# Final per-layer-embedding gate projection recast as a seven-product block scheme, with its evacuation, sigmoid and output stores regrouped

A Trainium2 kernel in raw Bass, reviewed for correctness before it was run.

## The reference

~~~python
import math
import jax
import jax.numpy as jnp
from jax import lax
import numpy as np
D_MODEL = 1024
BATCH = 1
SEQ = 256
DEPTH = 1
PLE_DIM = 256
EPS = 1e-6
GDN_HEADS = 8
GDN_DK = 128
GDN_DV = 128
GDN_CONV = 4
GDN_CHUNK = 64
GDN_QK = GDN_HEADS * GDN_DK
GDN_V = GDN_HEADS * GDN_DV
FOX_HEADS = 16
FOX_HD = 64
FOX_W = FOX_HEADS * FOX_HD
FOX_QBLOCK = 128
N_EXPERTS = 64
TOP_K = 8
D_EXPERT = 256
D_SHARED = 256
ROUTED_SCALE = 2.5
MOE_TOKEN_BLOCK = 128
IN_SPLITS = (2 * GDN_QK + GDN_V, GDN_V, GDN_HEADS, GDN_HEADS, 3 * FOX_W, FOX_HEADS, 2 * D_MODEL)
D_IN = 2 * GDN_QK + 2 * GDN_V + 2 * GDN_HEADS + 3 * FOX_W + FOX_HEADS + 2 * D_MODEL
kernel_name = 'hybrid_gdn_fox_moe_block'
def rms_norm(x, gain):
    xf = x.astype(jnp.float32)
    y = xf * lax.rsqrt(jnp.mean(xf * xf, axis=-1, keepdims=True) + EPS)
    return (y * gain.astype(jnp.float32)).astype(x.dtype)
def l2_norm(x):
    xf = x.astype(jnp.float32)
    return xf * lax.rsqrt(jnp.sum(xf * xf, axis=-1, keepdims=True) + EPS)
def split_cols(t, sizes):
    out, off = [], 0
    for n in sizes:
        out.append(t[..., off:off + n])
        off += n
    return out
def causal_depthwise_conv(x, w):
    c = x.shape[-1]
    return lax.conv_general_dilated(
        x, w[:, None, :].astype(x.dtype), window_strides=(1,), padding=[(GDN_CONV - 1, 0)],
        dimension_numbers=('NWC', 'WIO', 'NWC'), feature_group_count=c)
def gated_delta_rule(q, k, v, log_alpha, beta):
    f32 = jnp.float32
    B, S, H, DK = q.shape
    DV = v.shape[-1]
    C = GDN_CHUNK
    N = S // C
    def chunks(t):
        t = t.astype(f32).reshape((B, N, C, H) + t.shape[3:])
        return jnp.moveaxis(t, 3, 1)
    q = chunks(q) * (DK ** -0.5)
    k = chunks(k)
    v = chunks(v)
    beta = chunks(beta)
    g = jnp.cumsum(chunks(log_alpha), axis=-1)
    causal = jnp.tril(jnp.ones((C, C), bool))
    strict = jnp.tril(jnp.ones((C, C), bool), -1)
    decay = jnp.exp(jnp.where(causal, g[..., :, None] - g[..., None, :], -jnp.inf))
    kk = jnp.einsum('bhnid,bhnjd->bhnij', k, k)
    lower = jnp.where(strict, beta[..., :, None] * kk * decay, 0.0)
    a_mat = lower + jnp.eye(C, dtype=f32)
    rhs = jnp.concatenate([v * beta[..., None], k * (beta * jnp.exp(g))[..., None]], axis=-1)
    sol = lax.linalg.triangular_solve(a_mat, rhs, left_side=True, lower=True, unit_diagonal=True)
    u, w = sol[..., :DV], sol[..., DV:]
    qk = jnp.where(causal, jnp.einsum('bhnid,bhnjd->bhnij', q, k) * decay, 0.0)
    g_last = g[..., -1]
    k_tail = k * jnp.exp(g_last[..., None] - g)[..., None]
    q_g = q * jnp.exp(g)[..., None]
    xs = tuple(jnp.moveaxis(t, 2, 0) for t in (q_g, qk, u, w, k_tail, g_last))
    def step(state, inp):
        q_c, qk_c, u_c, w_c, kt_c, gl_c = inp
        v_new = u_c - jnp.einsum('bhck,bhkv->bhcv', w_c, state)
        o_c = jnp.einsum('bhck,bhkv->bhcv', q_c, state) + jnp.einsum('bhij,bhjv->bhiv', qk_c, v_new)
        state = state * jnp.exp(gl_c)[..., None, None] + jnp.einsum('bhck,bhcv->bhkv', kt_c, v_new)
        return state, o_c
    s0 = jnp.zeros((B, H, DK, DV), f32)
    _, o = lax.scan(step, s0, xs)
    o = jnp.moveaxis(o, 0, 2)
    return jnp.moveaxis(o, 1, 3).reshape(B, S, H, DV)
def forgetting_attention(q, k, v, log_f):
    f32 = jnp.float32
    B, S, H, D = q.shape
    c = jnp.moveaxis(jnp.cumsum(log_f.astype(f32), axis=1), 1, 2)
    scale = D ** -0.5
    outs = []
    for blk in range(S // FOX_QBLOCK):
        q0, q1 = blk * FOX_QBLOCK, (blk + 1) * FOX_QBLOCK
        s = jnp.einsum('bqhd,bkhd->bhqk', q[:, q0:q1], k[:, :q1], preferred_element_type=f32) * scale
        s = s + c[:, :, q0:q1, None] - c[:, :, None, :q1]
        mask = (q0 + jnp.arange(FOX_QBLOCK))[:, None] >= jnp.arange(q1)[None, :]
        probs = jax.nn.softmax(jnp.where(mask, s, -jnp.inf), axis=-1)
        outs.append(jnp.einsum('bhqk,bkhd->bqhd', probs.astype(v.dtype), v[:, :q1]))
    return jnp.concatenate(outs, axis=1)
def routed_moe(hn, w_router, router_bias, we_gate, we_up, we_down, ws_gate, ws_up, ws_down):
    f32 = jnp.float32
    B, S, D = hn.shape
    t = hn.reshape(B * S, D)
    scores = jax.nn.sigmoid(jnp.dot(t, w_router, preferred_element_type=f32))
    _, idx = lax.top_k(scores + router_bias.astype(f32), TOP_K)
    sel = jnp.take_along_axis(scores, idx, axis=-1)
    wts = sel / jnp.sum(sel, axis=-1, keepdims=True) * ROUTED_SCALE
    gates = jnp.einsum('tk,tke->te', wts, jax.nn.one_hot(idx, N_EXPERTS, dtype=f32))
    nb = t.shape[0] // MOE_TOKEN_BLOCK
    def block(args):
        tb, gb = args
        a = jnp.einsum('td,edf->tef', tb, we_gate)
        b = jnp.einsum('td,edf->tef', tb, we_up)
        hid = jax.nn.silu(a) * b * gb[..., None].astype(tb.dtype)
        return jnp.einsum('tef,efd->td', hid, we_down)
    routed = lax.map(block, (t.reshape(nb, MOE_TOKEN_BLOCK, D), gates.reshape(nb, MOE_TOKEN_BLOCK, N_EXPERTS)))
    routed = routed.reshape(B, S, D)
    shared = jnp.einsum('bsf,fd->bsd', jax.nn.silu(jnp.einsum('bsd,df->bsf', hn, ws_gate)) * jnp.einsum('bsd,df->bsf', hn, ws_up), ws_down)
    return routed + shared
def setup_inputs(seed: int = 0) -> dict:
    key = jax.random.key(seed)
    ks = jax.random.split(key, 32)
    f32 = jnp.float32
    L = DEPTH
    def nrm(k, shape, fan_in):
        return jax.random.normal(k, shape, f32) * (fan_in ** -0.5)
    def gain(k, shape):
        return 1.0 + 0.05 * jax.random.normal(k, shape, f32)
    dt = jnp.exp(jax.random.uniform(ks[5], (L, GDN_HEADS), f32, math.log(1e-3), math.log(0.1)))
    return {
        'x': jax.random.normal(ks[0], (BATCH, SEQ, D_MODEL), f32),
        'p': jax.random.normal(ks[1], (DEPTH, BATCH, SEQ, PLE_DIM), f32),
        'norm_mix': gain(ks[2], (L, D_MODEL)),
        'w_in': nrm(ks[3], (L, D_MODEL, D_IN), D_MODEL),
        'conv_w': nrm(ks[4], (L, GDN_CONV, 2 * GDN_QK + GDN_V), GDN_CONV),
        'a_log': jnp.log(jax.random.uniform(ks[6], (L, GDN_HEADS), f32, 1.0, 16.0)),
        'dt_bias': dt + jnp.log(-jnp.expm1(-dt)),
        'gdn_norm': gain(ks[7], (L, GDN_DV)),
        'fox_f_bias': 3.0 + 0.5 * jax.random.normal(ks[8], (L, FOX_HEADS), f32),
        'q_norm': gain(ks[9], (L, FOX_HD)),
        'k_norm': gain(ks[10], (L, FOX_HD)),
        'w_branch_gdn': nrm(ks[11], (L, GDN_V, D_MODEL), GDN_V),
        'w_branch_fox': nrm(ks[12], (L, FOX_W, D_MODEL), FOX_W),
        'w_out': nrm(ks[13], (L, D_MODEL, D_MODEL), D_MODEL),
        'norm_ffn': gain(ks[14], (L, D_MODEL)),
        'w_router': nrm(ks[15], (L, D_MODEL, N_EXPERTS), D_MODEL),
        'router_bias': 0.01 * jax.random.normal(ks[16], (L, N_EXPERTS), f32),
        'we_gate': nrm(ks[17], (L, N_EXPERTS, D_MODEL, D_EXPERT), D_MODEL),
        'we_up': nrm(ks[18], (L, N_EXPERTS, D_MODEL, D_EXPERT), D_MODEL),
        'we_down': nrm(ks[19], (L, N_EXPERTS, D_EXPERT, D_MODEL), D_EXPERT),
        'ws_gate': nrm(ks[20], (L, D_MODEL, D_SHARED), D_MODEL),
        'ws_up': nrm(ks[21], (L, D_MODEL, D_SHARED), D_MODEL),
        'ws_down': nrm(ks[22], (L, D_SHARED, D_MODEL), D_SHARED),
        'w_ple': nrm(ks[23], (L, PLE_DIM, D_MODEL), PLE_DIM),
        'ple_norm': gain(ks[24], (L, D_MODEL)),
        'ple_gate_norm': gain(ks[25], (L, D_MODEL)),
        'w_ple_gate': nrm(ks[26], (L, D_MODEL, D_MODEL), D_MODEL),
    }
def reference(x, p, norm_mix, w_in, conv_w, a_log, dt_bias, gdn_norm, fox_f_bias, q_norm, k_norm,
              w_branch_gdn, w_branch_fox, w_out, norm_ffn, w_router, router_bias,
              we_gate, we_up, we_down, ws_gate, ws_up, ws_down,
              w_ple, ple_norm, ple_gate_norm, w_ple_gate):
    f32 = jnp.float32
    B, S, _ = x.shape
    h = x
    for i in range(DEPTH):
        xn = rms_norm(h, norm_mix[i])
        proj = jnp.einsum('bsd,de->bse', xn, w_in[i])
        gdn_qkv, gdn_z, gdn_a, gdn_b, fox_qkv, fox_f, merge = split_cols(proj, IN_SPLITS)
        qkv = jax.nn.silu(causal_depthwise_conv(gdn_qkv, conv_w[i]))
        q_a = l2_norm(qkv[..., :GDN_QK].reshape(B, S, GDN_HEADS, GDN_DK))
        k_a = l2_norm(qkv[..., GDN_QK:2 * GDN_QK].reshape(B, S, GDN_HEADS, GDN_DK))
        v_a = qkv[..., 2 * GDN_QK:].reshape(B, S, GDN_HEADS, GDN_DV)
        log_alpha = -jnp.exp(a_log[i].astype(f32)) * jax.nn.softplus(gdn_a.astype(f32) + dt_bias[i].astype(f32))
        beta = jax.nn.sigmoid(gdn_b.astype(f32))
        o_a = gated_delta_rule(q_a, k_a, v_a, log_alpha, beta)
        o_a = rms_norm(o_a, gdn_norm[i]) * jax.nn.silu(gdn_z.reshape(B, S, GDN_HEADS, GDN_DV).astype(f32))
        y_a = jnp.einsum('bse,ed->bsd', o_a.reshape(B, S, GDN_V).astype(h.dtype), w_branch_gdn[i])
        q_f = rms_norm(fox_qkv[..., :FOX_W].reshape(B, S, FOX_HEADS, FOX_HD), q_norm[i])
        k_f = rms_norm(fox_qkv[..., FOX_W:2 * FOX_W].reshape(B, S, FOX_HEADS, FOX_HD), k_norm[i])
        v_f = fox_qkv[..., 2 * FOX_W:].reshape(B, S, FOX_HEADS, FOX_HD)
        log_f = jax.nn.log_sigmoid(fox_f.astype(f32) + fox_f_bias[i].astype(f32))
        o_f = forgetting_attention(q_f, k_f, v_f, log_f)
        y_f = jnp.einsum('bse,ed->bsd', o_f.reshape(B, S, FOX_W).astype(h.dtype), w_branch_fox[i])
        gate_a = jax.nn.sigmoid(merge[..., :D_MODEL])
        gate_f = jax.nn.sigmoid(merge[..., D_MODEL:])
        h = h + jnp.einsum('bsd,de->bse', gate_a * y_a + gate_f * y_f, w_out[i])
        h = h + routed_moe(rms_norm(h, norm_ffn[i]), w_router[i], router_bias[i], we_gate[i], we_up[i],
                           we_down[i], ws_gate[i], ws_up[i], ws_down[i])
        e = rms_norm(jnp.einsum('bsp,pd->bsd', p[i], w_ple[i]), ple_norm[i])
        g = jax.nn.sigmoid(jnp.einsum('bsd,de->bse', rms_norm(h, ple_gate_norm[i]), w_ple_gate[i]))
        h = h + g * e
    return h
_drawn_inputs = setup_inputs
def setup_inputs(seed=0):
    import zlib
    import numpy as np
    out = dict(_drawn_inputs(seed))
    spreads = {}
    factors = {'ple_norm': 3.012, 'ple_gate_norm': 7.603}
    for name, (base, spread) in spreads.items():
        noise = np.random.default_rng([zlib.crc32(name.encode()), seed]).standard_normal(out[name].shape)
        drawn = base * np.exp(spread * noise) if base else spread * noise
        out[name] = jnp.asarray(drawn.astype(out[name].dtype))
    for name, factor in factors.items():
        out[name] = (out[name] * factor).astype(out[name].dtype)
    return out
~~~

## The kernel before

This version passed the check below.

Parts that the change does not touch are left out, as marked.

~~~python
from contextlib import ExitStack
import concourse.bass as bass
from concourse import mybir
P = 128
F32 = mybir.dt.float32
BF16 = mybir.dt.bfloat16
ALU = mybir.AluOpType
ACT = mybir.ActivationFunctionType
AX = mybir.AxisListType
S, D = 256, 1024
NT = S // P
KC = D // P
GH, DK = 8, 128
FH, FD = 16, 64
NE, TOPK, DE = 64, 8, 256
ROUTED_SCALE = 2.5
EPS = 1e-6
BLK = 32
NB = P // BLK
MASKED = -1e30
C_QKV, C_Z, C_AB, C_FOX, C_F, C_MERGE = 0, 3072, 4096, 4112, 7184, 7200
WT = 512
A_SLOTS = 3
CAP = 32
PAIRS = NE // 2
EW = KC * DE
PAIR_WORDS = 6 * EW
LOOKAHEAD = 4
SLOTS = 3
TURNS = tuple(len(range(i, PAIRS, SLOTS)) for i in range(SLOTS))
R_CONV, R_NMIX, R_NFFN, R_NPG, R_GDN, R_QN, R_KN, R_ALL = 0, 96, 104, 112, 120, 121, 122, 123
# ... lines 32 to 36 left out
TQ_ORDER = ((2, 0), (2, 1), (3, 0), (3, 1), (0, 0), (0, 1), (1, 0), (1, 1))
BESIDE_FOX = {(0, 0): ["tq.0.5", "tq.1.5", "kk.0", "kk.1"], (0, 1): ["bbT", "kk.2", "kk.3"],
              (1, 0): ["bb.0", "bb.1", "bb.2", "bb.3"], (1, 1): ["qk.0", "qk.1"], (2, 0): ["qk.2", "qk.3"]}
BESIDE_ATTENTION = ("merge.2.1", "merge.3.0", "merge.3.1", "ya.0.0", "ya.0.1", "ya.1.0", "ya.1.1")
# ... lines 41 to 79 left out
def program(nc, x, p, norm_mix, w_in, conv_w, a_log, dt_bias, gdn_norm, fox_f_bias, q_norm, k_norm,
# ... lines 81 to 83 left out
    with ctx:
        def sb(name, shape, dt=F32):
            return ctx.enter_context(nc.sbuf_tensor(name, shape, dt))
        def sem(name):
            return ctx.enter_context(nc.semaphore(name))
        bank = [ctx.enter_context(nc.psum_tensor(f"bank{i}", [P, 512], F32)) for i in range(8)]
# ... lines 90 to 101 left out
        NX = NE + LOOKAHEAD
# ... lines 103 to 123 left out
        A_WORDS = 45056
        arena = sb("arena", [P, A_WORDS])
        def at(lo, n):
            assert lo + n <= A_WORDS
            return arena[:, lo:lo + n]
# ... lines 129 to 131 left out
        TDT = RF + 6144
        TLT, TMT, TX, TV, TPB = (TDT + 2048 * i for i in range(1, 6))
        def prob(lo, n=16):
            return at(lo, n * P).rearrange("p (b t) -> p b t", b=n)
        qkvT = prob(R1, 48).rearrange("p (c n) t -> p c (n t)", n=NT)
# ... lines 137 to 144 left out
        NR = NB * 2 * GH
# ... lines 146 to 151 left out
        lbox, xbox, vbox = (nc.dram_tensor(q, (NB, 2 * GH, BLK, BLK), F32, kind="Internal").ap() for q in ("lbox", "xbox", "vbox"))
# ... lines 153 to 166 left out
        mixT = at(36864, 2048).rearrange("p (c t) -> p c t", c=KC)
        pair_at = [24576, 12288, 0]
        ering = [at(lo, PAIR_WORDS) for lo in pair_at]
        gu_in = [r[:, 0:4 * EW].rearrange("p (m e w) -> p m e w", m=2, e=2) for r in ering]
        d_in = [r[:, 4 * EW:6 * EW].rearrange("p (e w) -> p e w", e=2) for r in ering]
        D0, D1, D2 = (lo + 4 * EW for lo in pair_at)
        B0 = 3 * PAIR_WORDS
        hparts = at(B0, 3072).bitcast(BF16).rearrange("p (k n c) -> p k n c", k=3, n=NT)
        ngain = at(B0 + 2048, D)
        e_t = at(B0 + 3072, 2048).rearrange("p (n c) -> p n c", n=NT)
        xg = at(B0 + 5120, D).rearrange("p (c s) -> p c s", c=KC)
        y = at(B0 + 6144, D)
        wple = at(B0 + 5120, 2048).rearrange("p (c d) -> p c d", c=2)
        p_t = at(B0 + 7168, 512).rearrange("p (n c) -> p n c", n=NT)
        pT = at(B0 + 7680, 512).rearrange("p (c t) -> p c t", c=2)
        hid, sil = at(B0 + 7168, 256), at(B0 + 7424, 256)
        hidT = at(B0 + 7680, 256).rearrange("p (c t) -> p c t", c=2)
        spare = actT[:, :, :].rearrange("p c t -> p (c t)")
        spread = [spare[:, P * i:P * i + P] for i in range(SLOTS)]
        hn = at(D0, 2048).rearrange("p (n c) -> p n c", n=NT)
        plen, ejunk = at(D0 + 2048, D), at(D0 + 3072, 512)
        sgw = at(D1, EW).rearrange("p (c f) -> p c f", c=KC)
        suw = at(D1 + EW, EW).rearrange("p (c f) -> p c f", c=KC)
        sdw = at(D2, EW).rearrange("p (c d) -> p c d", c=2)
        shid = [at(D2 + EW + 256 * i, 256) for i in range(2)]
        ssil = [at(D2 + EW + 512 + 256 * i, 256) for i in range(2)]
        shidT = [at(D2 + EW + 1024 + 256 * i, 256).rearrange("p (c t) -> p c t", c=2) for i in range(2)]
        wpg = [at(pair_at[2] + i * KC * WT, KC * WT).rearrange("p (c n) -> p c n", c=KC) for i in range(2)]
        gt = at(D2, 2048).rearrange("p (n c) -> p n c", n=NT)
        x_loaded = [sem(f"x_loaded{n}") for n in range(NT)]
        rows_loaded, bias_loaded, small_loaded = (sem(s) for s in ("rows_loaded", "bias_loaded", "small_loaded"))
        w_loaded = [sem(f"w_loaded{i}") for i in range(A_SLOTS)]
        router_loaded = sem("router_loaded")
        first_loaded = sem("first_loaded")
        consts = sem("consts")
        zeroed = sem("zeroed")
        l_boxed, l_loaded = sem("l_boxed"), sem("l_loaded")
        solved, xv_boxed, xv_loaded = sem("solved"), sem("xv_boxed"), sem("xv_loaded")
        filled = [sem(f"filled{i}") for i in range(8)]
        drained = [sem(f"drained{i}") for i in range(8)]
        dve_step, act_step, pool_step = sem("dve_step"), sem("act_step"), sem("pool_step")
        sumsq = sem("sumsq")
        rinv_made = sem("rinv_made")
        xn_ready = sem("xn_ready")
        conv_done = sem("conv_done")
        soft = sem("soft")
        beta_ready = sem("beta_ready")
        logs_ready = sem("logs_ready")
        gstat = sem("gstat")
        geg = sem("geg")
        pick_made, gb_split, cf_split = sem("pick_made"), sem("gb_split"), sem("cf_split")
# ... lines 218 to 231 left out
        sdw_loaded = sem("sdw_loaded")
        ess, erinv, hT_ready = sem("ess"), sem("erinv"), sem("hT_ready")
        shared_loaded, ngain_loaded = sem("shared_loaded"), sem("ngain_loaded")
        gu_loaded = [sem(f"gu_loaded{i}") for i in range(SLOTS)]
        d_loaded = [sem(f"d_loaded{i}") for i in range(SLOTS)]
        gu_silu = sem("gu_silu")
        hidT_filled, hidT_ready, shared_done = sem("hidT_filled"), sem("hidT_ready"), sem("shared_done")
        parts_ready, gparts_ready = sem("parts_ready"), sem("gparts_ready")
        passes_ready = sem("passes_ready")
        onehot_ready = sem("onehot_ready")
        xa_filled, xb_filled = sem("xa_filled"), sem("xb_filled")
        xa_ready, xb_ready = sem("xa_ready"), sem("xb_ready")
        place_filled, place_ready = sem("place_filled"), sem("place_ready")
        pgu_filled, psilu, phid_ready = sem("pgu_filled"), sem("psilu"), sem("phid_ready")
        phidT_filled, phidT_ready = sem("phidT_filled"), sem("phidT_ready")
        y_filled = [sem("y0_filled"), sem("y1_filled")]
        y_ready = [sem("y0_ready"), sem("y1_ready")]
        spread_made, place_half, iota_moved, gate_mask = (sem(q) for q in ("spread_made", "place_half", "iota_moved", "gate_mask"))
        added = sem("added")
        wpg_loaded = sem("wpg_loaded")
        sg_ready, out_ready, out_stored = sem("sg_ready"), sem("out_ready"), sem("out_stored")
        pg_filled = sem("pg_filled")
        fills = bank_fills()
        place = {name: (i % 8, i // 8) for i, name in enumerate(fills)}
        def ps(name):
            return bank[place[name][0]]
        def wait_filled(eng, name):
            b, turn = place[name]
            eng.wait_ge(filled[b], turn + 1)
        def wait_drained(eng, name):
            b, turn = place[name]
            eng.wait_ge(drained[b], turn + 1)
        w_in2, = (w_in[0],)
        wtiles = [(w_in2, C_QKV + WT * t, f"qkv.{2 * t + 1}") for t in range(6)]
        wtiles += [(w_in2, C_FOX + WT * j, f"fox.{j}.1") for j in range(6)]
        wtiles += [(w_in2, C_Z + WT * j, f"z.{j}.1") for j in range(2)]
        wtiles += [(w_in2, C_MERGE + WT * j, f"merge.{j}.1") for j in range(4)]
        wtiles += [(w_branch_gdn[0], WT * j, f"ya.{j}.1") for j in range(2)]
        wtiles += [(w_branch_fox[0], WT * j, f"yf.{j}.1") for j in range(2)]
        wtiles += [(w_out[0], WT * j, f"wo.{j}.1") for j in range(2)]
        W_QKV, W_FOX, W_Z, W_MERGE, W_YA, W_YF, W_WO = 0, 6, 12, 14, 18, 20, 22
        block = ctx.enter_context(nc.Block())
        ss_x = [stats(NT) for _ in range(3)]
        rinv_x = [stats(NT) for _ in range(3)]
        u_s = stats(64).rearrange("p (n c) -> p n c", n=NT)
        l_s = stats(64).rearrange("p (n c) -> p n c", n=NT)
# ... lines 278 to 309 left out
        def _(sp):
# ... lines 311 to 319 left out
            for r, v in ((R_QN, q_norm), (R_KN, k_norm)):
                for half in range(2):
                    sp.dma_start(rv[r:r + 1, FD * half:FD * half + FD], v).then_inc(rows_loaded, 16)
            def load(t):
                src, c0, _ = wtiles[t]
# ... lines 325 to 401 left out
            sp.wait_ge(parts_ready, 2 * NT)
            load_down(0, slice(0, 2))
            sp.wait_ge(shared_done, 1)
            load_down(2, slice(4, 6))
            with sp.Fori(0, PAIRS // SLOTS - 1) as k:
                for s in range(SLOTS):
                    load_pair(s, bass.ds(k * 6 + (6 + 2 * s), 2), k * SLOTS + (s + 1))
            for i in range(PAIRS // SLOTS * SLOTS, PAIRS):
                load_pair(i % SLOTS, slice(2 * i, 2 * i + 2), i - SLOTS + 1)
            sp.wait_ge(passes_ready, 1)
            np_sp = sp.value_load(passes[0:1, 0:1], min_val=1, max_val=P // CAP)
            with sp.If(np_sp > 1):
                with sp.Fori(1, np_sp) as r:
                    with sp.Fori(0, PAIRS // SLOTS) as k:
                        for s in range(SLOTS):
                            load_pair(s, bass.ds(k * 6 + 2 * s, 2), r * PAIRS + k * SLOTS + (s - 1))
                    for i in range(PAIRS // SLOTS * SLOTS, PAIRS):
                        load_pair(i % SLOTS, slice(2 * i, 2 * i + 2), r * PAIRS + (i - 1))
            sp.wait_ge(pgu_filled, sp.value_load(passes[0:1, 2:3], min_val=PAIRS - 2, max_val=PAIRS * (P // CAP) - 2))
            for j in range(2):
                sp.dma_start(wpg[j], w_ple_gate[0].rearrange("(c q) n -> q c n", q=P)[:, :, WT * j:WT * j + WT]).then_inc(wpg_loaded, 16)
            for n in range(NT):
                for j in range(2):
                    sp.wait_ge(out_ready, 2 * n + j + 1)
                    sp.dma_start(out[0, n * P:(n + 1) * P, WT * j:WT * j + WT], gt[:, n, WT * j:WT * j + WT]).then_inc(out_stored, 16)
            sp.wait_ge(out_stored, 16 * 2 * NT)
        @block.gpsimd
        def _(pool):
            g = nc.gpsimd
            steps = [0]
            def seq(ins):
                steps[0] += 1
                ins.then_inc(pool_step, 1)
                pool.wait_ge(pool_step, steps[0])
            def select(t, src, op, fill, base, pattern, mult):
                return g.affine_select(out=t, in_=src, compare_op=op, fill=fill, base=base, pattern=pattern, channel_multiplier=mult)
            g.memset(ident[:, :], 0.0).then_inc(pool_step, 1)
            g.memset(ones[:, :], 1.0).then_inc(pool_step, 1)
            g.memset(nhalf[:, :], -0.5).then_inc(pool_step, 1)
            g.memset(bias3[:, 8:16], 0.0).then_inc(pool_step, 1)
            g.memset(negm[:, :], 0.0).then_inc(pool_step, 1)
            steps[0] = 5
            pool.wait_ge(pool_step, 5)
            select(ident[:, :], ident[:, :], ALU.not_equal, 1.0, 0, [[-1, P]], 1).then_inc(consts, 1)
            g.iota(iota[:, :], [[1, CAP]], base=0, channel_multiplier=0, allow_small_or_imprecise_dtypes=True).then_inc(consts, 1)
            og = own_gate[:, :].rearrange("p (b k) -> p b k", b=4)
            seq(select(og, ones[:, 0:12].rearrange("p (b k) -> p b k", b=4), ALU.is_ge, 0.0, 0, [[-CAP, 4], [0, 3]], 1))
            select(og, og, ALU.is_ge, 0.0, CAP - 1, [[CAP, 4], [0, 3]], -1).then_inc(gate_mask, 1)
            pool.wait_ge(consts, 1)
            def roots(k):
                for n in range(NT):
                    pool.wait_ge(sumsq, NT * k + n + 1)
                    seq(g.tensor_scalar(rinv_x[k][:, n:n + 1], ss_x[k][:, n:n + 1], 1.0 / D, EPS, ALU.mult, ALU.add))
                    g.tensor_tensor(rinv_x[k][:, n:n + 1], rinv_x[k][:, n:n + 1], nhalf[:, 0:1], ALU.pow).then_inc(rinv_made, 1)
            roots(0)
            g.tensor_copy(identb[:, :], ident[:, :]).then_inc(consts, 1)
# ... lines 458 to 470 left out
            g.memset(xblk[:, 0:BLK * BLK:BLK + 1], 1.0).then_inc(zeroed, 1)
            for i, (j, n) in enumerate(TQ_ORDER):
                pool.wait_ge(qkss, i + 1)
                v = qk_ri[:, n, 4 * j:4 * j + 4]
# ... lines 475 to 493 left out
            for n in range(NT):
                pool.wait_ge(ess, 2 * n + 2)
                seq(g.tensor_tensor(e_ri[:, n:n + 1], e_ss[:, 2 * n:2 * n + 1], e_ss[:, 2 * n + 1:2 * n + 2], ALU.add))
                seq(g.tensor_scalar(e_ri[:, n:n + 1], e_ri[:, n:n + 1], 1.0 / D, EPS, ALU.mult, ALU.add))
                g.tensor_tensor(e_ri[:, n:n + 1], e_ri[:, n:n + 1], nhalf[:, 0:1], ALU.pow).then_inc(erinv, 1)
            roots(2)
        @block.scalar
        def _(act):
# ... lines 502 to 507 left out
            def squares(k, src, junk, ready=None):
                for n in range(NT):
# ... lines 510 to 513 left out
                    a.activation(junk[:, n, :], src[:, n, :], ACT.Square, accum_out=ss_x[k][:, n:n + 1]).then_inc(sumsq, 1)
            def drain(name, dst, func=ACT.Copy, cols_used=512, **kw):
                wait_filled(act, name)
                a.activation(dst, ps(name)[:, 0:cols_used] if len(dst.shape) == 2 else
                             ps(name)[:, 0:cols_used].rearrange("p (a b) -> p a b", a=dst.shape[1]), func, **kw).then_inc(drained[place[name][0]], 1)
            squares(0, h, xn)
            act.wait_ge(logs_ready, 1)
            seq(a.activation(t_s, t_s, ACT.Exp, scale=-1.0))
            a.activation(l_s, t_s, ACT.Ln, bias=1.0).then_inc(soft, 1)
            a.activation(beta, u_s[:, :, 8:16], ACT.Exp, scale=-1.0).then_inc(soft, 1)
            a.activation(nega[:, :], nega[:, :], ACT.Exp).then_inc(soft, 1)
            for c in range(12):
# ... lines 526 to 535 left out
            for i, (j, n) in enumerate(TQ_ORDER):
                nm = f"tq.{n}.{j}"
                if n == 1 or j > 1:
                    wait_filled(act, nm)
                    a.activation(qk[:, n, WT * j:WT * j + WT], ps(nm)[:, :], ACT.Copy).then_inc(tq_copied, 1)
                if i > 3:
                    act.wait_ge(qkss, i - 3)
                drain(nm, sq[i % 4], ACT.Square)
            for j in range(6):
                for n in range(NT):
                    drain(f"fox.{j}.{n}", fox[:, n, WT * j:WT * j + WT])
            def halves(name, dst, lo, scale):
                wait_filled(act, name)
                for q in (0, 2 * BLK):
# ... lines 550 to 557 left out
            for j in range(2):
                hi = slice(2 * BLK, P)
                wait_filled(act, f"P6.{j}")
                a.activation(p6[hi, GH * j:GH * j + GH, :], ps(f"P6.{j}")[hi, :].rearrange("p (b t) -> p b t", b=GH), ACT.Copy).then_inc(drained[place[f"P6.{j}"][0]], 1)
            drain("z.1.0", zs[:, 0, WT:2 * WT], ACT.Silu)
            for j in range(2):
                lo = slice(0, 2 * BLK)
                wait_filled(act, f"V6.{j}")
                a.activation(vi[lo, GH * j:GH * j + GH, 2 * BLK:P], ps(f"V6.{j}")[lo, :].rearrange("p (b t) -> p b t", b=GH), ACT.Copy, scale=-1.0).then_inc(drained[place[f"V6.{j}"][0]], 1)
            drain("z.1.1", zs[:, 1, WT:2 * WT], ACT.Silu)
            for j in range(2):
# ... lines 569 to 625 left out
            for n in range(NT):
                for j in range(2):
                    drain(f"hT.{n}.{j}", actT[:, 4 * j:4 * j + 4, n * P:n * P + P])
            embedding(1, 1)
            drain("router", sg[:, :, :], ACT.Sigmoid, cols_used=P)
            for n in range(NT):
                act.wait_ge(xn_ready, NT + n + 1)
                a.activation(hparts[:, 0, n, :], hn[:, n, :], ACT.Copy).then_inc(parts_ready, 1)
            for n in range(NT):
                wait_filled(act, f"sh.{n}")
                a.activation(ssil[n], ps(f"sh.{n}")[:, 0:DE], ACT.Silu).then_inc(gu_silu, 1)
            for n in range(NT):
                act.wait_ge(hidT_filled, n + 1)
                a.activation(shidT[n], bank[6 + n][:, 0:DE].rearrange("p (c t) -> p c t", c=2), ACT.Copy).then_inc(hidT_ready, 1)
            def gathered(t):
                act.wait_ge(xa_filled, t)
                a.activation(xg[:, 0:4, :], bank[5][:, :].rearrange("p (c s) -> p c s", c=4), ACT.Copy).then_inc(xa_ready, 1)
            gathered(1)
            act.wait_ge(passes_ready, 1)
            np_act = act.value_load(passes[0:1, 1:2], min_val=PAIRS // 2, max_val=PAIRS // 2 * (P // CAP))
            with act.Fori(0, np_act) as k:
                for s in range(2):
                    t = k * 2 + (s + 1)
                    act.wait_ge(pgu_filled, t)
                    a.activation(sil, bank[4][:, 0:DE], ACT.Silu).then_inc(psilu, 1)
                    act.wait_ge(phidT_filled, t)
                    a.activation(hidT, bank[7][:, 0:DE].rearrange("p (c t) -> p c t", c=2), ACT.Copy).then_inc(phidT_ready, 1)
                    gathered(k * 2 + (s + 2))
                    act.wait_ge(y_filled[0], t)
                    a.activation(y[:, 0:WT], bank[4][:, :], ACT.Copy).then_inc(y_ready[0], 1)
            squares(2, h, hn, (6, 8))
            for n in range(NT):
                act.wait_ge(rinv_made, 2 * NT + n + 1)
                for j in range(2):
                    act.wait_ge(pg_filled, NT * n + j + 1)
                    a.activation(gt[:, n, WT * j:WT * j + WT], bank[4 + NT * j + n][:, :], ACT.Sigmoid, scale=rinv_x[2][:, n:n + 1]).then_inc(sg_ready, 1)
        @block.tensor
        def _(pe):
            t = nc.tensor
            def open_bank(name):
                b, turn = place[name]
                if turn > 0:
                    pe.wait_ge(drained[b], turn)
                return bank[b]
            def close(ins, name):
                ins.then_inc(filled[place[name][0]], 1)
            def transposes(name, srcs, rows_in=P):
                o = open_bank(name)
                for i, v in enumerate(srcs):
                    w = v.shape[1]
                    ins = t.transpose(o[0:w, i * P:i * P + rows_in], v, ident[0:rows_in, 0:rows_in])
                close(ins, name)
            def part_transposes(name, srcs):
                o = open_bank(name)[0:48, 0:P].bitcast(BF16)
                for i, v in enumerate(srcs):
                    ins = t.transpose(o[:, i * P:i * P + P], v.rearrange("p k b -> p (k b)"), identb[:, :])
                close(ins, name)
            def project(name, w, n, lhs=actT):
                o = open_bank(name)
                for c in range(KC):
                    ins = t.matmul(o[:, :], lhs[:, c, n * P:n * P + P], w[:, c, :], start=(c == 0), stop=(c == KC - 1))
                close(ins, name)
            def weights(k):
# ... lines 689 to 705 left out
            def spread_rows(name):
# ... lines 707 to 713 left out
                close(ins, name)
            def problems(name, lhs, rhs, hs=range(4)):
                o = open_bank(name)
                for i, b in enumerate(hs):
# ... lines 718 to 779 left out
            part_transposes("cT", [cf3[:, n] for n in range(NT)])
            def corner32(name, lhs, rhs):
                o = open_bank(name)
                for b in range(2 * GH):
# ... lines 784 to 786 left out
                close(ins, name)
            def corner64(name, lhs, rhs, out):
                o = open_bank(name)
                j = int(name.split(".")[1])
# ... lines 791 to 958 left out
            for b in range(8):
                if b != place["rank"][0]:
                    pe.wait_ge(drained[b], len([1 for q in fills if place[q][0] == b]))
            for n in range(NT):
                for c in range(2):
# ... lines 964 to 983 left out
            def places(e2):
                t.transpose(bank[7][:, DE:DE + CAP * 2].bitcast(BF16), onehot[:, :], identb[:, :])
                t.matmul(bank[7][:, 400:412], onehot[:, :], gparts[:, :, e2, :], start=True, stop=True).then_inc(place_filled, 1)
            def add_to_tokens(s):
                for j in range(2):
                    for n in range(NT):
                        hp = slice(2 * CAP * n, 2 * CAP * n + 2 * CAP)
                        ins = t.matmul(bank[2 * n + j][:, :], spread[s][hp, :], y[hp, WT * j:WT * j + WT],
                                       start=False, stop=False, skip_group_check=True)
                ins.then_inc(added, 1)
            pe.wait_ge(parts_ready, 2 * NT)
            gather(1)
# ... lines 996 to 1028 left out
            with pe.Fori(0, np_pe) as r:
                pair(0, 1, r * PAIRS, r * TURNS[0] + 1, slice(2, 4))
                with pe.Fori(0, PAIRS // SLOTS) as k:
                    for i in range(1, SLOTS + 1):
                        s = i % SLOTS
                        pair(s, i - 1, r * PAIRS + k * SLOTS + i, r * TURNS[s] + k + (2 if s == 0 else 1), bass.ds(k * 6 + (2 * i + 2), 2))
                pair(1, 0, r * PAIRS + (PAIRS - 1), r * TURNS[1] + TURNS[1], slice(NE, NE + 2))
            last = np_pe * PAIRS
            pe.wait_ge(y_ready[0], last + 1)
            pe.wait_ge(y_ready[1], last + 1)
            pe.wait_ge(place_ready, last + 1)
            for n in range(NT):
                hp = slice(2 * CAP * n, 2 * CAP * n + 2 * CAP)
                for j in range(2):
                    t.matmul(bank[2 * n + j][:, :], spread[1][hp, :], y[hp, WT * j:WT * j + WT],
                             start=False, stop=True, skip_group_check=True).then_inc(added, 1)
            for n in range(NT):
                pe.wait_ge(h_ready, 4 + 2 * n + 2)
                for j in range(2):
                    for c in range(4):
                        ins = t.transpose(bank[2 * n + j][:, c * P:c * P + P], h[:, n, (4 * j + c) * P:(4 * j + c + 1) * P], ident[:, :])
                    ins.then_inc(hidT_filled, 1)
            pe.wait_ge(wpg_loaded, 32)
            for n in range(NT):
                pe.wait_ge(hT_ready, 2 * n + 2)
                for j in range(2):
                    for c in range(KC):
                        ins = t.matmul(bank[4 + NT * j + n][:, :], actT[:, c, n * P:n * P + P], wpg[j][:, c, :], start=(c == 0), stop=(c == KC - 1))
                    ins.then_inc(pg_filled, 1)
        @block.vector
        def _(dve):
            v = nc.vector
            steps = [0]
            def step(ins):
                steps[0] += 1
                ins.then_inc(dve_step, 1)
                return steps[0]
            def seq(ins):
                dve.wait_ge(dve_step, step(ins))
            def close(ins, name):
                ins.then_inc(drained[place[name][0]], 1)
            def blocks4(name, n=4):
                return ps(name)[:, 0:n * P].rearrange("p (a b) -> p a b", a=n)
            def norm(k, dst):
                for n in range(NT):
                    if k == 0:
                        dve.wait_ge(x_loaded[n], 16)
                    dve.wait_ge(rinv_made, NT * k + n + 1)
                    v.tensor_scalar(dst[:, n, :], h[:, n, :], rinv_x[k][:, n:n + 1], None, ALU.mult).then_inc(xn_ready, 1)
            norm(0, xn)
            wait_filled(dve, "cols")
# ... lines 1080 to 1082 left out
            for n in range(NT):
                for j in range(2):
                    nm = f"xT.{n}.{j}"
                    wait_filled(dve, nm)
                    close(v.tensor_tensor(actT[:, 4 * j:4 * j + 4, n * P:n * P + P], blocks4(nm), bc(cols[:, R_NMIX + 4 * j:R_NMIX + 4 * j + 4], 2, P), ALU.mult), nm)
            def split(q, done):
                g2, r2 = gb[:, 16 * q:16 * q + 16], gb_rest[:, 16 * q:16 * q + 16]
                seq(v.tensor_copy(gb3[:, q, 0, :], g2))
                seq(v.tensor_tensor(r2, g2, gb3[:, q, 0, :], ALU.subtract))
                seq(v.tensor_copy(gb3[:, q, 1, :], r2))
                v.tensor_tensor(gb3[:, q, 2, :], r2, gb3[:, q, 1, :], ALU.subtract).then_inc(done, 1)
            for c2 in range(12):
                nm = f"qkv.{c2}"
                wait_filled(dve, nm)
                for s in range(4):
                    for i in range(2):
                        ct = 2 * c2 + i
                        wcol = cols[:, R_CONV + 24 * (3 - s) + ct:R_CONV + 24 * (3 - s) + ct + 1]
                        src = ps(nm)[:, i * S:i * S + S - s]
                        dst = qkvT[:, ct, s:S]
                        if s == 0:
                            k = step(v.tensor_scalar(dst, src, wcol, None, ALU.mult))
                        else:
                            dve.wait_ge(dve_step, k - 1 + i if s == 1 else k - 1)
# ... lines 1107 to 1111 left out
                if c2 == 1:
# ... lines 1113 to 1124 left out
                    seq(v.tensor_scalar(t_s[:, :, 16:32], u_s[:, :, 16:32], 0.0, None, ALU.min))
                    v.tensor_tensor(la[:, :, 8:24], t_s[:, :, 16:32], l_s[:, :, 16:32], ALU.subtract).then_inc(logs_ready, 1)
                    seq(v.tensor_scalar(beta, beta, 1.0, None, ALU.add))
                    seq(v.reciprocal(beta, beta))
# ... lines 1129 to 1141 left out
                if c2 == 3:
# ... lines 1143 to 1147 left out
                    seq(v.tensor_copy(cf3[:, :, 1, :], c2_))
                    v.tensor_tensor(cf3[:, :, 2, :], c2_, cf3[:, :, 1, :], ALU.subtract).then_inc(cf_split, 1)
                if 5 <= c2 < 9:
                    j = c2 - 5
# ... lines 1152 to 1163 left out
                if c2 == 10:
                    for j in range(4):
                        dve.wait_ge(d_masked, j + 1)
                        v.tensor_tensor(lT[:, 4 * j:4 * j + 4, :], dT[:, 4 * j:4 * j + 4, :], bc(stri[:, :], 1, 4), ALU.mult).then_inc(d_masked, 1)
            def square_sums(lo, hi):
                for i in range(lo, hi):
                    j, n = TQ_ORDER[i]
                    wait_drained(dve, f"tq.{n}.{j}")
                    v.tensor_reduce(qk_ss[:, n, 4 * j:4 * j + 4], sq[i % 4].rearrange("p (a b) -> p a b", a=4), AX.X, ALU.add).then_inc(qkss, 1)
            def values(j):
                for n in range(NT):
                    nm = f"tq.{n}.{4 + j}"
                    wait_filled(dve, nm)
                    close(v.tensor_tensor(vbeta[:, GH * n + 4 * j:GH * n + 4 * j + 4, :], blocks4(nm), bc(beta[:, n, 4 * j:4 * j + 4], 2, P), ALU.mult), nm)
            def scaled_products(kind, dst, j):
                nm = f"{kind}.{j}"
                wait_filled(dve, nm)
# ... lines 1181 to 1244 left out
            def key_decays(*js):
                for j in js:
                    nm = f"cb.{j}"
                    wait_filled(dve, nm)
                    if j == 5:
                        for n in range(NT):
                            for half in range(2):
                                wait_filled(dve, f"oT.{n}.{half}")
                    src = ps(nm)[:, :].rearrange("p (f k) -> p f k", f=2)
                    dst = cbm[:, 2 * j:2 * j + 2, :]
# ... lines 1255 to 1292 left out
            def maxima(g):
# ... lines 1294 to 1299 left out
                for f in (2 * g, 2 * g + 1):
                    sc = scores[f % 4]
                    wait_drained(dve, f"s.{f}")
                    v.tensor_reduce(mx[:, 2 * f:2 * f + 1], sc[:, 0:P], AX.X, ALU.max, negate=True).then_inc(smax, 1)
                    v.tensor_reduce(mx[:, 2 * f + 1:2 * f + 2], sc[:, P:3 * P], AX.X, ALU.max, negate=True).then_inc(smax, 1)
            maxima(0)
            for g in range(8):
# ... lines 1307 to 1345 left out
            for n in range(NT):
                dve.wait_ge(rinv_made, NT + n + 1)
                v.scalar_tensor_tensor(out=hn[:, n, :].rearrange("p (c q) -> p c q", c=KC), in0=h[:, n, :].rearrange("p (q c) -> p c q", c=KC),
                                       scalar=rinv_x[1][:, n:n + 1], in1=ngain.rearrange("p (q c) -> p c q", c=KC),
# ... lines 1350 to 1374 left out
            for n in range(NT):
                seq(v.tensor_copy(hparts[:, 1, n, :], hn[:, n, :]))
                v.tensor_tensor(hparts[:, 2, n, :], hn[:, n, :], hparts[:, 1, n, :], ALU.subtract).then_inc(parts_ready, 1)
            for n in range(NT):
                dve.wait_ge(gu_silu, n + 1)
# ... lines 1380 to 1394 left out
            seq(v.tensor_scalar(passes[:, 1:2], q, float(PAIRS // 2), None, ALU.mult))
            v.tensor_scalar(passes[:, 2:3], q, float(PAIRS), -2.0, ALU.mult, ALU.add).then_inc(passes_ready, 1)
            r1 = sel[:, :, :]
            gp = lambda k: gparts[:, :, 0:NE, k]
# ... lines 1399 to 1404 left out
            def place_tokens(e2):
                dst = onehot[:, :].rearrange("p (n e s) -> p n e s", n=NT, e=2)
                return v.tensor_tensor(dst, bc(bc(iota[:, :], 1, 2), 1, NT), bc(posx[:, :, e2], 3, CAP), ALU.is_equal).then_inc(onehot_ready, 1)
            place_tokens(slice(0, 2))
            wait_drained(dve, "e.1.1")
# ... lines 1410 to 1421 left out
            place_tokens(slice(2, 4))
            np_dve = dve.value_load(passes[0:1, 0:1], min_val=1, max_val=P // CAP)
            def pair(following, before, e2):
                dve.wait_ge(psilu, before + 1)
# ... lines 1426 to 1438 left out
                dve.wait_ge(y_filled[1], before + 1)
                v.tensor_copy(y[:, WT:D], bank[5][:, :]).then_inc(y_ready[1], 1)
            with dve.Fori(0, np_dve) as r:
                pair(1, r * PAIRS, slice(4, 6))
                with dve.Fori(0, PAIRS // SLOTS) as k:
                    for i in range(1, SLOTS + 1):
                        pair((i + 1) % SLOTS, r * PAIRS + k * SLOTS + i, bass.ds(k * 6 + (2 * i + 4), 2))
                pair(0, r * PAIRS + (PAIRS - 1), slice(NE + 2, NE + 4))
                dve.wait_ge(onehot_ready, r * PAIRS + (PAIRS + 3))
                v.tensor_scalar(iota[:, :], iota[:, :], float(CAP), None, ALU.add).then_inc(iota_moved, 1)
                dve.wait_ge(iota_moved, r + 1)
            for n in range(NT):
                for j in range(2):
                    dve.wait_ge(added, np_dve * PAIRS + (2 * n + j + 1))
                    hv = h[:, n, WT * j:WT * j + WT]
                    v.tensor_tensor(hv, hv, bank[2 * n + j][:, :], ALU.add).then_inc(h_ready, 1)
            for n in range(NT):
                for j in range(2):
                    dve.wait_ge(hidT_filled, NT + 2 * n + j + 1)
                    src = bank[2 * n + j][:, :].rearrange("p (a b) -> p a b", a=4)
                    v.tensor_tensor(actT[:, 4 * j:4 * j + 4, n * P:n * P + P], src, bc(cols[:, R_NPG + 4 * j:R_NPG + 4 * j + 4], 2, P), ALU.mult).then_inc(hT_ready, 1)
            dve.wait_ge(erinv, NT)
            for n in range(NT):
                for j in range(2):
                    dve.wait_ge(sg_ready, NT * n + j + 1)
                    o = gt[:, n, WT * j:WT * j + WT]
                    seq(v.scalar_tensor_tensor(out=o, in0=e_t[:, n, WT * j:WT * j + WT], scalar=e_ri[:, n:n + 1], in1=o, op0=ALU.mult, op1=ALU.mult))
                    v.tensor_tensor(o, o, h[:, n, WT * j:WT * j + WT], ALU.add).then_inc(out_ready, 1)
_INS = ['x', 'p', 'norm_mix', 'w_in', 'conv_w', 'a_log', 'dt_bias', 'gdn_norm', 'fox_f_bias', 'q_norm', 'k_norm',
        'w_branch_gdn', 'w_branch_fox', 'w_out', 'norm_ffn', 'w_router', 'router_bias', 'we_gate', 'we_up', 'we_down',
        'ws_gate', 'ws_up', 'ws_down', 'w_ple', 'ple_norm', 'ple_gate_norm', 'w_ple_gate']
def kernel(**inputs):
    import numpy as np
    import concourse.bacc as bacc
    from concourse.bass_utils import run_bass_kernel_spmd
    nc = bacc.Bacc("TRN2", target_bir_lowering=False, num_devices=1)
    arrays, args = {}, []
    for name in _INS:
        a = np.ascontiguousarray(inputs[name])
        arrays[f"in_{name}"] = a
        args.append(nc.dram_tensor(f"in_{name}", a.shape, mybir.dt.from_np(a.dtype), kind="ExternalInput").ap())
    res = nc.dram_tensor("out_0", (1, S, D), F32, kind="ExternalOutput").ap()
    program(nc, *args, res)
    r = run_bass_kernel_spmd(nc, [arrays], core_ids=[0])
    return r.results[0]["out_0"]
~~~

## The change

The closing gate projection multiplies 256 tokens by a 1024×1024 weight as a 2×2 block product over token halves, contraction halves and column halves. The change uses the Winograd form of Strassen's method, so PE does seven half-depth block products instead of eight. VectorE forms the block sums and differences in expert-ring space that is free by then and joins the products into `gt`. ScalarE keeps the two reused products in SBUF and applies the scaled sigmoid, and the output leaves in five blocks as each finishes.

~~~diff
--- before.py
+++ after.py
@@ -192,8 +192,15 @@
         ssil = [at(D2 + EW + 512 + 256 * i, 256) for i in range(2)]
         shidT = [at(D2 + EW + 1024 + 256 * i, 256).rearrange("p (c t) -> p c t", c=2) for i in range(2)]
         wpg = [at(pair_at[2] + i * KC * WT, KC * WT).rearrange("p (c n) -> p c n", c=KC) for i in range(2)]
         gt = at(D2, 2048).rearrange("p (n c) -> p n c", n=NT)
+        GC = KC // 2
+        GBLOCKS = ((0, 0, 0, WT), (0, 1, WT, D), (1, 1, WT, D), (1, 0, 0, S), (1, 0, S, WT))
+        gb00, gb10 = wpg[0][:, 0:GC, :], wpg[0][:, GC:KC, :]
+        gb01, gb11 = wpg[1][:, 0:GC, :], wpg[1][:, GC:KC, :]
+        gdif = at(pair_at[0], GC * WT).rearrange("p (c n) -> p c n", c=GC)
+        gtok = [at(pair_at[0] + GC * WT + GC * P * i, GC * P).rearrange("p (c t) -> p c t", c=GC) for i in range(4)]
+        g1, g5 = (at(pair_at[1] + WT * i, WT) for i in range(2))
         x_loaded = [sem(f"x_loaded{n}") for n in range(NT)]
         rows_loaded, bias_loaded, small_loaded = (sem(s) for s in ("rows_loaded", "bias_loaded", "small_loaded"))
         w_loaded = [sem(f"w_loaded{i}") for i in range(A_SLOTS)]
         router_loaded = sem("router_loaded")
@@ -250,8 +257,9 @@
         added = sem("added")
         wpg_loaded = sem("wpg_loaded")
         sg_ready, out_ready, out_stored = sem("sg_ready"), sem("out_ready"), sem("out_stored")
         pg_filled = sem("pg_filled")
+        gdif_made, gtok_made, gkept, gjoined = sem("gdif_made"), sem("gtok_made"), sem("gkept"), sem("gjoined")
         fills = bank_fills()
         place = {name: (i % 8, i // 8) for i, name in enumerate(fills)}
         def ps(name):
             return bank[place[name][0]]
@@ -419,13 +427,12 @@
                         load_pair(i % SLOTS, slice(2 * i, 2 * i + 2), r * PAIRS + (i - 1))
             sp.wait_ge(pgu_filled, sp.value_load(passes[0:1, 2:3], min_val=PAIRS - 2, max_val=PAIRS * (P // CAP) - 2))
             for j in range(2):
                 sp.dma_start(wpg[j], w_ple_gate[0].rearrange("(c q) n -> q c n", q=P)[:, :, WT * j:WT * j + WT]).then_inc(wpg_loaded, 16)
-            for n in range(NT):
-                for j in range(2):
-                    sp.wait_ge(out_ready, 2 * n + j + 1)
-                    sp.dma_start(out[0, n * P:(n + 1) * P, WT * j:WT * j + WT], gt[:, n, WT * j:WT * j + WT]).then_inc(out_stored, 16)
-            sp.wait_ge(out_stored, 16 * 2 * NT)
+            for i, (n, _, lo, hi) in enumerate(GBLOCKS):
+                sp.wait_ge(out_ready, i + 1)
+                sp.dma_start(out[0, n * P:(n + 1) * P, lo:hi], gt[:, n, lo:hi]).then_inc(out_stored, 16)
+            sp.wait_ge(out_stored, 16 * len(GBLOCKS))
         @block.gpsimd
         def _(pool):
             g = nc.gpsimd
             steps = [0]
@@ -653,13 +660,15 @@
                     gathered(k * 2 + (s + 2))
                     act.wait_ge(y_filled[0], t)
                     a.activation(y[:, 0:WT], bank[4][:, :], ACT.Copy).then_inc(y_ready[0], 1)
             squares(2, h, hn, (6, 8))
-            for n in range(NT):
-                act.wait_ge(rinv_made, 2 * NT + n + 1)
-                for j in range(2):
-                    act.wait_ge(pg_filled, NT * n + j + 1)
-                    a.activation(gt[:, n, WT * j:WT * j + WT], bank[4 + NT * j + n][:, :], ACT.Sigmoid, scale=rinv_x[2][:, n:n + 1]).then_inc(sg_ready, 1)
+            for i, (dst, b) in enumerate(((g1, 4), (g5, 6))):
+                act.wait_ge(pg_filled, (1, 3)[i])
+                a.activation(dst, bank[b][:, :], ACT.Copy).then_inc(gkept, 1)
+            act.wait_ge(rinv_made, 3 * NT)
+            for i, (n, _, lo, hi) in enumerate(GBLOCKS):
+                act.wait_ge(gjoined, (1, 3, 5, 6, 7)[i])
+                a.activation(gt[:, n, lo:hi], gt[:, n, lo:hi], ACT.Sigmoid, scale=rinv_x[2][:, n:n + 1]).then_inc(sg_ready, 1)
         @block.tensor
         def _(pe):
             t = nc.tensor
             def open_bank(name):
@@ -1048,14 +1057,32 @@
                     for c in range(4):
                         ins = t.transpose(bank[2 * n + j][:, c * P:c * P + P], h[:, n, (4 * j + c) * P:(4 * j + c + 1) * P], ident[:, :])
                     ins.then_inc(hidT_filled, 1)
             pe.wait_ge(wpg_loaded, 32)
-            for n in range(NT):
-                pe.wait_ge(hT_ready, 2 * n + 2)
-                for j in range(2):
-                    for c in range(KC):
-                        ins = t.matmul(bank[4 + NT * j + n][:, :], actT[:, c, n * P:n * P + P], wpg[j][:, c, :], start=(c == 0), stop=(c == KC - 1))
-                    ins.then_inc(pg_filled, 1)
+            def gate_product(o, lhs, rhs, fresh=True):
+                for c in range(GC):
+                    ins = t.matmul(o, lhs[:, c, :], rhs[:, c, :], start=fresh and c == 0, stop=c == GC - 1, skip_group_check=not fresh)
+                ins.then_inc(pg_filled, 1)
+            pe.wait_ge(hT_ready, 1)
+            gate_product(bank[4][:, :], actT[:, 0:GC, 0:P], gb00)
+            pe.wait_ge(hT_ready, 2)
+            gate_product(bank[5][:, :], actT[:, GC:KC, 0:P], gb10)
+            pe.wait_ge(gtok_made, 1)
+            pe.wait_ge(gdif_made, 1)
+            gate_product(bank[6][:, :], gtok[0], gdif)
+            pe.wait_ge(gtok_made, 3)
+            pe.wait_ge(gdif_made, 2)
+            gate_product(bank[7][:, :], gtok[2], gb00)
+            pe.wait_ge(gtok_made, 4)
+            pe.wait_ge(gkept, 2)
+            gate_product(bank[6][:, :], gtok[3], gb11, False)
+            pe.wait_ge(gdif_made, 3)
+            pe.wait_ge(gjoined, 2)
+            gate_product(bank[7][:, :], gtok[1], gb01, False)
+            pe.wait_ge(gdif_made, 4)
+            pe.wait_ge(hT_ready, 2 * NT)
+            for half in range(2):
+                gate_product(bank[half][:, 0:S], actT[:, GC:KC, P:S], gdif[:, :, half * S:half * S + S])
         @block.vector
         def _(dve):
             v = nc.vector
             steps = [0]
@@ -1456,15 +1483,56 @@
                 for j in range(2):
                     dve.wait_ge(hidT_filled, NT + 2 * n + j + 1)
                     src = bank[2 * n + j][:, :].rearrange("p (a b) -> p a b", a=4)
                     v.tensor_tensor(actT[:, 4 * j:4 * j + 4, n * P:n * P + P], src, bc(cols[:, R_NPG + 4 * j:R_NPG + 4 * j + 4], 2, P), ALU.mult).then_inc(hT_ready, 1)
+            dve.wait_ge(hT_ready, 2 * NT)
+            a00, a01 = actT[:, 0:GC, 0:P], actT[:, GC:KC, 0:P]
+            a10, a11 = actT[:, 0:GC, P:S], actT[:, GC:KC, P:S]
+            dve.wait_ge(added, np_dve * PAIRS + 4)
+            v.tensor_tensor(gtok[0], a10, a11, ALU.add).then_inc(gtok_made, 1)
+            dve.wait_ge(wpg_loaded, 32)
+            v.tensor_tensor(gdif, gb01, gb00, ALU.subtract).then_inc(gdif_made, 1)
+            v.tensor_tensor(gtok[1], a00, a10, ALU.subtract).then_inc(gtok_made, 1)
+            dve.wait_ge(gtok_made, 1)
+            v.tensor_tensor(gtok[2], gtok[0], a00, ALU.subtract).then_inc(gtok_made, 1)
+            dve.wait_ge(gdif_made, 1)
+            dve.wait_ge(pg_filled, 1)
+            v.tensor_tensor(gb00, gb11, gdif, ALU.subtract).then_inc(gdif_made, 1)
+            dve.wait_ge(gtok_made, 3)
+            v.tensor_tensor(gtok[3], a01, gtok[2], ALU.subtract).then_inc(gtok_made, 1)
             dve.wait_ge(erinv, NT)
-            for n in range(NT):
-                for j in range(2):
-                    dve.wait_ge(sg_ready, NT * n + j + 1)
-                    o = gt[:, n, WT * j:WT * j + WT]
-                    seq(v.scalar_tensor_tensor(out=o, in0=e_t[:, n, WT * j:WT * j + WT], scalar=e_ri[:, n:n + 1], in1=o, op0=ALU.mult, op1=ALU.mult))
-                    v.tensor_tensor(o, o, h[:, n, WT * j:WT * j + WT], ALU.add).then_inc(out_ready, 1)
+            def gated_out(i):
+                n, _, lo, hi = GBLOCKS[i]
+                dve.wait_ge(sg_ready, i + 1)
+                o = gt[:, n, lo:hi]
+                seq(v.scalar_tensor_tensor(out=o, in0=e_t[:, n, lo:hi], scalar=e_ri[:, n:n + 1], in1=o, op0=ALU.mult, op1=ALU.mult))
+                v.tensor_tensor(o, o, h[:, n, lo:hi], ALU.add).then_inc(out_ready, 1)
+            dve.wait_ge(gkept, 1)
+            dve.wait_ge(pg_filled, 2)
+            v.tensor_tensor(gt[:, 0, 0:WT], g1, bank[5][:, :], ALU.add).then_inc(gjoined, 1)
+            v.tensor_tensor(gb01, gb11, gb01, ALU.subtract).then_inc(gdif_made, 1)
+            dve.wait_ge(gdif_made, 3)
+            dve.wait_ge(pg_filled, 3)
+            v.tensor_tensor(gdif, gb10, gb00, ALU.subtract).then_inc(gdif_made, 1)
+            dve.wait_ge(pg_filled, 4)
+            v.tensor_tensor(gt[:, 0, WT:D], g1, bank[7][:, :], ALU.add).then_inc(gjoined, 1)
+            gated_out(0)
+            dve.wait_ge(pg_filled, 5)
+            dve.wait_ge(gjoined, 2)
+            v.tensor_tensor(gt[:, 0, WT:D], gt[:, 0, WT:D], bank[6][:, :], ALU.add).then_inc(gjoined, 1)
+            gated_out(1)
+            dve.wait_ge(pg_filled, 6)
+            dve.wait_ge(gkept, 2)
+            v.tensor_tensor(gt[:, 1, 0:WT], g1, bank[7][:, :], ALU.add).then_inc(gjoined, 1)
+            dve.wait_ge(gjoined, 4)
+            v.tensor_tensor(gt[:, 1, WT:D], gt[:, 1, 0:WT], g5, ALU.add).then_inc(gjoined, 1)
+            dve.wait_ge(pg_filled, 7)
+            v.tensor_tensor(gt[:, 1, 0:S], gt[:, 1, 0:S], bank[0][:, 0:S], ALU.add).then_inc(gjoined, 1)
+            gated_out(2)
+            dve.wait_ge(pg_filled, 8)
+            v.tensor_tensor(gt[:, 1, S:WT], gt[:, 1, S:WT], bank[1][:, 0:S], ALU.add).then_inc(gjoined, 1)
+            gated_out(3)
+            gated_out(4)
 _INS = ['x', 'p', 'norm_mix', 'w_in', 'conv_w', 'a_log', 'dt_bias', 'gdn_norm', 'fox_f_bias', 'q_norm', 'k_norm',
         'w_branch_gdn', 'w_branch_fox', 'w_out', 'norm_ffn', 'w_router', 'router_bias', 'we_gate', 'we_up', 'we_down',
         'ws_gate', 'ws_up', 'ws_down', 'w_ple', 'ple_norm', 'ple_gate_norm', 'w_ple_gate']
 def kernel(**inputs):
~~~

## The check

The check is the build for the chip, then a run in the instruction-level simulator with its race detector on. The run must end, and the outputs must be finite and agree with the reference within bounds. The ways it can end:

A. it passes
B. a data race: two accesses to the same memory (SBUF, PSUM or DRAM) that nothing orders, a PSUM bank conflict among them
C. a semaphore race: a wait that different increments can meet, or an increment or clear that is not ordered with a wait and can change what the wait sees
D. deadlock or hang: instructions wait on each other for ever, whether the build finds the cycle, the simulator stops, or the run times out
E. NaN or inf turns up in an output or on the way
F. wrong values: finite, but they differ from the reference by more than the check allows
G. a read of memory that was never written or still holds another tile's data, or an access out of bounds
H. the build refuses the kernel: no space, an operand or instruction that the hardware rules do not allow, or a check of the builder such as low-precision accumulation
I. the chip stops the program with an error

## The review, before the run

**Algebra.** Let `a` be the token blocks and `b` the weight blocks.
- `gtok[0..3]` hold S1=a10+a11, S3=a00−a10, S2=S1−a00 and S4=a01−S2.
- `gdif` is T1=b01−b00, `gb00` becomes T2=b11−T1, `gb01` becomes T3=b11−b01, and `gdif` is then rewritten as b10−T2.
- C00 = P1+P2 is bank 4 plus bank 5.
- C01 = P1+P6+P5+P3 is `g1`, then bank 7, then the accumulated bank 6.
- U3 = P1+P6+P7. C11 = U3+`g5`, and C10 = U3+a11(b10−T2).

All signs agree, and `GBLOCKS` covers every output column once.

**Space.** `gdif` and `gtok` occupy words 24576–28672, the gate/up part of ring slot 0. `g1` and `g5` occupy 12288–13312 in slot 1. `gt` stays at 8192–10240 and `wpg` at 0–8192. The last pairs (29, 30, 31) use slots 2, 0 and 1. VectorE has waited `added` to `np_dve * PAIRS + 4`, and ScalarE writes `g1` after `pg_filled` 1. Both waits follow PE's last ring reads. The squares' junk in `hn` starts at 32768, so there is no overlap.

**Weights overwritten in place.**
- `gb00` is rewritten after `pg_filled` 1 (P1 has read it) and `gdif_made` 1 (the T1 read). P6 waits `gdif_made` 2.
- `gb01` has no PE reader before P7, which waits `gdif_made` 3.
- `gdif` is rewritten after `pg_filled` 3 (P5 done). P4 waits `gdif_made` 4.
- `gb10` and `gb11` are never written.
- PE and VectorE both wait `wpg_loaded` 32.

**PSUM.** The `pg_filled` order is P1/bank 4, P2/5, P5/6, P6/7, P3/6, P7/7, then P4 halves in banks 0 and 1.
- P3 adds into bank 6 only after `gkept` 2, when ScalarE has read it.
- P7 adds into bank 7 only after `gjoined` 2, when VectorE has read it.
- Banks 0 and 1 are refilled after `hT_ready` 4. VectorE's reads of them were numbers 1 and 2.
- Before this phase PE waits both `y_ready` semaphores and `place_ready`, which closes the expert-loop readers of banks 4–7.
- P5 and P6 start with `start=True`. P3 and P7 use `start=False` with `skip_group_check`. The Trainium skill's PSUM page says the stop flag changes no written bit and engine reads do not touch the bits, so they add.

**Earlier PE start.** `hT_ready` 1 covers exactly `actT[:, 0:4, 0:P]`, which is P1's operand. `hT_ready` 2 covers P2's.

**Counts.** `gjoined` is made seven times. ScalarE waits 1, 3, 5, 6, 7, matching the last join of each block. `gtok_made` reaches 4, `gdif_made` 4, `gkept` 2, `sg_ready` 5 and `out_ready` 5. SP waits 80 on `out_stored` for five DMAs. Each new compute semaphore is incremented by one engine in order, so no wait is ambiguous.

**Cycles.** P1 and P2 need only `actT` and `wpg`. P5 needs VectorE work that precedes every `gkept` wait. `gated_out(0)` needs `gkept` 2, `rinv_made` 6 and `gjoined` 1, all obtainable earlier. P3 needs `gkept` 2, P7 needs `gjoined` 2, and P4 needs `gdif_made` 4, which is issued before `gated_out(0)`. No cycle remains.

**VectorE's own dependences.** Reads of fresh results are guarded by `hT_ready` 4, `gtok_made` 1 and 3, `gdif_made` 1 and 3, `gjoined` 2 and 4, and `seq`.

**Least trusted place.** The add that rewrites `gt[:, 1, 0:S]` follows the instruction that reads `gt[:, 1, 0:WT]` for C11. No wait on `gjoined` 5 stands between them. This is write-after-read on one in-order engine, so the later write cannot overtake the earlier read. The value it does read is covered by `gjoined` 4. The old code does wait on `onehot_ready` before moving `iota`, a similar case, so a strict detector is a small risk.

**Numerics.** Everything stays fp32. Intermediate blocks grow a few times over the direct product, so logits with a spread of about 7.6 should move by roughly 1e-5. That is harmless after the sigmoid.

**Operands.** Shapes are 128×128 by 128×512 or 128×256. Each joining add has at most one PSUM input, and all SBUF inputs start at partition 0.

Chances: A 82, B 8, C 2, D 2, E 0, F 3, G 1, H 2, I 0.

Forecast: A.

## The result

The version failed with a data race.

~~~text
RaceCondition: Single-core race (core 0)
WRITE(arena) without proper synchronization with prior op READ(arena) which is DVE instruction #724, but this WRITE is only synchronized with DVE instructions through #723.
Prior Instruction I-4350 : DVE TensorTensor wait:S[gjoined]>=4 out=[dt.float32@arena_set+9728:[[45056, 128], [1, 512]]] in=[dt.float32@arena_set+9216:[[45056, 128], [1, 512]], dt.float32@arena_set+12800:[[45056, 128], [1, 512]]] op=AluOpType.add  update:S[gjoined]++1
Current Instruction I-4352 : DVE TensorTensor wait:S[pg_filled]>=7 out=[dt.float32@arena_set+9216:[[45056, 128], [1, 256]]] in=[dt.float32@arena_set+9216:[[45056, 128], [1, 256]], dt.float32@bank0_set:[[512, 128], [1, 256]]] op=AluOpType.add  update:S[gjoined]++1
~~~

## The repair

A later version passed the same check. Against the failing version:

~~~diff
--- before.py
+++ after.py
@@ -1519,18 +1519,19 @@
             dve.wait_ge(pg_filled, 5)
             dve.wait_ge(gjoined, 2)
             v.tensor_tensor(gt[:, 0, WT:D], gt[:, 0, WT:D], bank[6][:, :], ALU.add).then_inc(gjoined, 1)
             gated_out(1)
             dve.wait_ge(pg_filled, 6)
             dve.wait_ge(gkept, 2)
             v.tensor_tensor(gt[:, 1, 0:WT], g1, bank[7][:, :], ALU.add).then_inc(gjoined, 1)
             dve.wait_ge(gjoined, 4)
             v.tensor_tensor(gt[:, 1, WT:D], gt[:, 1, 0:WT], g5, ALU.add).then_inc(gjoined, 1)
+            dve.wait_ge(gjoined, 5)
             dve.wait_ge(pg_filled, 7)
             v.tensor_tensor(gt[:, 1, 0:S], gt[:, 1, 0:S], bank[0][:, 0:S], ALU.add).then_inc(gjoined, 1)
             gated_out(2)
             dve.wait_ge(pg_filled, 8)
             v.tensor_tensor(gt[:, 1, S:WT], gt[:, 1, S:WT], bank[1][:, 0:S], ALU.add).then_inc(gjoined, 1)
             gated_out(3)
             gated_out(4)
 _INS = ['x', 'p', 'norm_mix', 'w_in', 'conv_w', 'a_log', 'dt_bias', 'gdn_norm', 'fox_f_bias', 'q_norm', 'k_norm',
         'w_branch_gdn', 'w_branch_fox', 'w_out', 'norm_ffn', 'w_router', 'router_bias', 'we_gate', 'we_up', 'we_down',
~~~

## Why

The race is between two neighbouring VectorE instructions on the same words of `arena`. The reader is the C11 join, `v.tensor_tensor(gt[:, 1, WT:D], gt[:, 1, 0:WT], g5, ALU.add).then_inc(gjoined, 1)`. The writer is the next one, `v.tensor_tensor(gt[:, 1, 0:S], gt[:, 1, 0:S], bank[0][:, 0:S], ALU.add).then_inc(gjoined, 1)`, which updates the first half of C10 in place.

The addresses identify the pair.
- `EW` is 8 × 256 = 2048, so `D2` is 0 + 4 × 2048 = 8192, where `gt` starts. `gt[:, 1, 0:WT]` is then words 9216–9728 and `gt[:, 1, WT:D]` starts at 9728.
- `g5` is 12288 + 512 = 12800.
- The prior instruction reads 9216 (512 words) and 12800 and writes 9728. The current one writes 9216 for 256 words. The overlap is 9216–9472.

Next, what orders them. The joins raise `gjoined` one at a time:
- 1 is C00, and 2 and 3 are the two C01 joins.
- 4 is U3 into `gt[:, 1, 0:WT]`.
- 5 is the C11 join, and 6 and 7 are the two C10 halves.

The C11 join waits `gjoined` 4, so VectorE has then observed everything through the U3 join, the VectorE instruction directly before it. That fits the message: the reader is #724 and synchronization reaches only #723.

Between reader and writer stands only `dve.wait_ge(pg_filled, 7)`. The seventh `pg_filled` is PE's first P4 half. PE reached it behind `gdif_made` 4, `hT_ready` 4, `gjoined` 2 and `gkept` 2, none of which depends on the C11 join. So no wait ahead of the writer says that the C11 join has finished reading. The detector does not accept VectorE's program order in its place.

The second C10 half, which writes `gt[:, 1, S:WT]`, overwrites words that the C11 join also reads, yet it was already ordered. It follows `gated_out(2)`, which waits `sg_ready` 3. ScalarE's third sigmoid had itself waited `gjoined` 5.

The repair is one line, `dve.wait_ge(gjoined, 5)`, placed before the first C10 half. Only VectorE increments `gjoined`, and only the C11 join's completion takes it to 5. The write therefore starts after the read has ended. This supplies the missing order itself; nothing is hidden from the checker. The other lines in the repair's hunk are unchanged context.

The later version passed, so no other race, deadlock or out-of-bounds value in the seven-product scheme was found by this check. The failing run stopped at the race and says nothing about its output values. Whether the overlapping read would ever have returned a changed value is not settled.

## On a chip

Nothing shown settles it. The Trainium skill's "VectorE: DVE Perf Modes" measures stale data between two instructions only for a same-engine read of a fresh result, not for a write that follows a read. The skill's PSUM page describes VectorE's queue as strict FIFO, which makes an overtaking write look unlikely, but that is an inference and not a measurement.

## The review in hindsight

The review found the exact pair and named it "Least trusted place": "No wait on `gjoined` 5 stands between them." It then closed the doubt with "This is write-after-read on one in-order engine, so the later write cannot overtake the earlier read", gave B 8 and forecast A. The cause was named, but another letter was chosen.

The unchecked assumption was that program order on one engine counts as synchronization for the detector. The evidence against it was in the review's own next sentences. The passing code waits with `dve.wait_ge(onehot_ready, r * PAIRS + (PAIRS + 3))` before VectorE rewrites `iota`, which VectorE's own `place_tokens` reads. That is a wait for a same-engine write after a read, and it should have been taken as the rule to test the new lines against.

The paragraph "VectorE's own dependences" checked only "Reads of fresh results". A second list, of each in-place write against the earlier VectorE reads of the same words, would have left exactly this one without a wait. The other counts, the addresses and the algebra in the review agree with the code and with the later pass.

## What to carry to other kernels

When a change adds in-place updates, check every overwrite against earlier reads of the same words, on the same engine too. In this check, program order on VectorE did not order a write behind the previous instruction's read. A wait on another engine's semaphore helps only if, directly or through a chain of waits, it implies that the reader has finished: here `pg_filled` 7 did not, while `sg_ready` 3 did. Where the passing code already waits in a like case, hold the new lines to the same rule.
